# A change to a kernel

A Trainium2 kernel in raw Bass. Each change is traced through the code before it is run; then its result is given, and at the end why.

## The inputs

From the reference program:

~~~python
D_MODEL = 1024
BATCH = 1
SEQ = 256
DEPTH = 2
CONV_CH = D_MODEL // 2
CONV_WIDTH = 31
NSA_HEADS = 8
NSA_KV_HEADS = 2
HEAD_DIM = (D_MODEL // 2) // NSA_HEADS
CMP_BLOCK = 32
CMP_STRIDE = 16
CMP_HIDDEN = 256
SEL_BLOCK = 64
SEL_TOP_N = 16
WINDOW = 512
Q_BLOCK = 128
FORCE_SCORE = 1e4
SHORT_CONV_WIDTH = 3
MEM_LEN = 256
XA_HEADS = 4
XA_HEAD_DIM = D_MODEL // XA_HEADS
N_GROUPS = 4
EXPERTS_PER_GROUP = 8
N_EXPERTS = N_GROUPS * EXPERTS_PER_GROUP
EXPERT_HIDDEN = D_MODEL // 2
EXPERT_TOP_K = 2
DISPATCH_ROWS = 256
DN_ALPHA = (2 * DEPTH) ** 0.25
DN_BETA = (8 * DEPTH) ** -0.25
LN_EPS = 1e-5
NEG_INF = -1e30
KV_COLS = NSA_KV_HEADS * HEAD_DIM
EVEN_SPLIT_SIZES = (CONV_CH, CONV_CH, NSA_HEADS * HEAD_DIM, KV_COLS, KV_COLS, KV_COLS, KV_COLS, KV_COLS, KV_COLS, 3 * NSA_HEADS)
EVEN_IN_COLS = sum(EVEN_SPLIT_SIZES)
kernel_name = 'hybrid_conformer_nsa_shortconv_hmoe'
~~~

The reference program's inputs, by name, type and shape:

~~~text
x: float32 [1, 256, 1024]
mem: float32 [1, 256, 1024]
mem_wk: float32 [1024, 1024]
mem_wv: float32 [1024, 1024]
ev_w_in: float32 [1, 1024, 2328]
ev_conv_w: float32 [1, 31, 512]
ev_conv_b: float32 [1, 512]
ev_cnorm_g: float32 [1, 512]
ev_cnorm_b: float32 [1, 512]
ev_cmp_pe_k: float32 [1, 32, 64]
ev_cmp_w1_k: float32 [1, 2048, 256]
ev_cmp_w2_k: float32 [1, 256, 64]
ev_cmp_pe_v: float32 [1, 32, 64]
ev_cmp_w1_v: float32 [1, 2048, 256]
ev_cmp_w2_v: float32 [1, 256, 64]
ev_w_out: float32 [1, 1024, 1024]
od_w_in: float32 [1, 1024, 3072]
od_conv_w: float32 [1, 3, 1024]
od_w_out: float32 [1, 1024, 1024]
ln_mix_g: float32 [2, 1024]
ln_mix_b: float32 [2, 1024]
xa_wq: float32 [2, 1024, 1024]
xa_wo: float32 [2, 1024, 1024]
ln_xa_g: float32 [2, 1024]
ln_xa_b: float32 [2, 1024]
moe_wg: float32 [2, 1024, 4]
moe_bg: float32 [2, 4]
moe_we: float32 [2, 1024, 4, 8]
moe_be: float32 [2, 4, 8]
moe_w1: float32 [2, 32, 1024, 512]
moe_w3: float32 [2, 32, 1024, 512]
moe_w2: float32 [2, 32, 512, 1024]
ln_ffn_g: float32 [2, 1024]
ln_ffn_b: float32 [2, 1024]
~~~

## The kernel

This version passes the check below. Parts that the changes do not touch are left out, as marked.

~~~python
from contextlib import ExitStack
import concourse.bass as bass
from concourse import mybir
F32 = mybir.dt.float32
BF16 = mybir.dt.bfloat16
U32 = mybir.dt.uint32
I32 = mybir.dt.int32
ACT = mybir.ActivationFunctionType
ALU = mybir.AluOpType
AX = mybir.AxisListType.X
P = 128
D = 1024
S = 256
TT = S // P
KC = D // P
DEPTH = 2
CONV_CH = D // 2
CC = CONV_CH // P
TAPS = 31
PAD = TAPS - 1
HEADS = 8
HD = (D // 2) // HEADS
CMP_STRIDE = 16
NCMP = (S - 32) // CMP_STRIDE + 1
XH = 4
NG = 4
EPG = 8
NE = NG * EPG
CAP = 64
PAIRS = NE // 2
ROUNDS = S // CAP
RING = 6
ALPHA = (2 * DEPTH) ** 0.25
EPS = 1e-5
NEG = -1e30
GELU_A = 0.044715
GELU_B = 0.7978845608028654
LN_COUNT = 3 * DEPTH
C_CB, C_CG, C_CN, C_OD, C_PK, C_PV, C_ALL = 0, 4, 8, 12, 36, 52, 68
class Steps:
    def __init__(self, eng, sem):
        self.eng, self.sem, self.n = eng, sem, 0
    def mark(self, ins):
        ins.then_inc(self.sem, 1)
        self.n += 1
        return self.n
    def wait(self, n=None):
        self.eng.wait_ge(self.sem, self.n if n is None else n)
    def do(self, ins):
        self.mark(ins)
        self.wait()
def program(nc, T, out):
    ctx = ExitStack()
    with ctx:
        def sb(name, shape, dt=F32):
            return ctx.enter_context(nc.sbuf_tensor(name, shape, dt))
        def sem(name):
            return ctx.enter_context(nc.semaphore(name))
# ... lines 59 to 70 left out
        xgT = kT[:, :, :].rearrange("p a b -> p (a b)").rearrange("p (k s) -> p k s", k=KC)
# ... lines 72 to 93 left out
        zero16 = sb("zero16", [P, 512], BF16)
        half = sb("half", [P, TT])
        iota = sb("iota", [P, CAP])
# ... lines 97 to 110 left out
        ohg = sb("ohg", [P, TT, NG])
        esel = sb("esel", [P, TT, 8])
        etmp = sb("etmp", [P, TT, NG, EPG])
        e01 = sb("e01", [P, 2, TT, EPG])
        rs = sb("rs", [P, 8, TT])
        mask = sb("mask", [P, TT, NE])
        place = sb("place", [P, TT, NE + 2])
        gate = sb("gate", [P, TT, NE + 2])
        counts = sb("counts", [P, 4, PAIRS])
        rounds = sb("rounds", [P, PAIRS, 2], I32)
# ... lines 121 to 134 left out
        hid, hidT, th, u512 = carve(probT, [("n", (512,)), ("c s", (4, P)), ("n", (512,)), ("n", (512,))])
        y, comb, disp, dispg = carve(prob, [
            ("n", (D,)),
            ("n", (S,)),
            ("t e s", (TT, 2, CAP)),
            ("t e s", (TT, 2, CAP))])
# ... lines 141 to 150 left out
        banks = [ctx.enter_context(nc.psum_tensor(f"bank{i}", [P, 512], F32)) for i in range(8)]
# ... lines 152 to 189 left out
        gexp = sem("gexp")
        eexp_in = sem("eexp_in")
        eexp = sem("eexp")
        mask_ready = sem("mask_ready")
        rounds_ready = sem("rounds_ready")
# ... lines 195 to 214 left out
        main = Family("first")
# ... lines 216 to 218 left out
        bank_of, fills, rotation = {}, [0] * 8, [0]
        moe_base = []
        def slot(key):
            return ring[:, slot_of[key][0], :]
        def wait_loaded(eng, key):
            s, n = slot_of[key]
            eng.wait_ge(loaded[s], 16 * n)
        def claim(pe, key, bank=None):
            b = rotation[0] if bank is None else bank
            if bank is None:
                rotation[0] = (b + 1) % 8
            if fills[b]:
                pe.wait_ge(bank_drained[b], fills[b])
            fills[b] += 1
            bank_of[key] = (b, fills[b])
            return banks[b]
        def filled(ins, key):
            ins.then_inc(bank_filled[bank_of[key][0]], 1)
        def wait_filled(eng, key):
            b, n = bank_of[key]
            eng.wait_ge(bank_filled[b], n)
            return banks[b]
        def drained(ins, key):
            ins.then_inc(bank_drained[bank_of[key][0]], 1)
        def wait_drained(eng, key):
            b, n = bank_of[key]
            eng.wait_ge(bank_drained[b], n)
        def load_rounds(eng, pair):
            at_ = rounds[0:1, bass.ds(pair, 1), :] if not isinstance(pair, int) else rounds[0:1, pair:pair + 1, :]
            n = eng.value_load(at_[:, 0, 0:1], min_val=0, max_val=ROUNDS - 1)
            before = eng.value_load(at_[:, 0, 1:2], min_val=0, max_val=8)
            return n, before
        block = ctx.enter_context(nc.Block())
        @block.sync
        def _(sp):
            at = [0]
            def load(key, dst_view, src):
                s = at[0] % RING
                at[0] += 1
                last = slot_last[s]
                if last is not None:
                    sp.wait_ge(last[0], last[1])
                slot_uses[s] += 1
                slot_of[key] = (s, slot_uses[s])
                order.append(key)
                slot_last[s] = (weights_used, len(order))
                sp.dma_start(dst_view(ring[:, s, :]), src).then_inc(loaded[s], 16)
            def load_cols(key, w, c0, n=512):
                load(key, lambda r: r[:, 0:KC * n].rearrange("p (k n) -> p k n", k=KC),
                     w[:, c0:c0 + n].rearrange("(p k) n -> p k n", k=KC))
            def load_out(key, w, c0):
                load(key, lambda r: r.rearrange("p (k n) -> p k n", k=KC),
                     w[:, c0:c0 + 512].rearrange("(k p) n -> p k n", p=P))
# ... lines 272 to 291 left out
            PARTS = (("moe_w1", "w1_used"), ("moe_w3", "hid_done"), ("moe_w2", "y_done"))
            def expert_weights(name, L, i, j):
                w = T[name][L].rearrange("(i j) a b -> i j a b", j=2)[i, j]
                return w.rearrange("(p k) n -> p (k n)", p=P)
            for L in range(DEPTH):
# ... lines 297 to 313 left out
                moe_base.append(list(slot_uses))
                sp.wait_ge(rounds_ready, L + 1)
                with sp.Fori(1, PAIRS) as i:
                    n, before = load_rounds(sp, i - 1)
# ... lines 318 to 320 left out
                    for s in range(RING):
                        if s % 2 == 0:
                            sp.wait_ge((main.w1_used, main.hid_done, main.y_done)[s // 2], i + L * PAIRS)
                        sp.dma_start(ring[:, s, :], expert_weights(PARTS[s // 2][0], L, i, s % 2)).then_inc(loaded[s], 16)
                n, before = load_rounds(sp, PAIRS - 1)
# ... lines 326 to 336 left out
        def _(pe):
            mm = nc.tensor.matmul
            used = [0]
            def release(ins, key):
                assert order[used[0]] == key, (order[used[0]], key)
                used[0] += 1
                ins.then_inc(weights_used, 1)
            def transposed(key, src):
                for t in range(TT):
                    if key[0] == "n":
                        pe.wait_ge(n_ready, 2 * key[1] + t + 1)
                    for h in range(2):
                        ps = claim(pe, (key, t, h))
                        for k in range(4):
                            cols_ = src[:, t, :].rearrange("p (q k) -> p k q", k=KC)[:, 4 * h + k, :]
                            ins = nc.tensor.transpose(ps[:, k * P:(k + 1) * P], cols_, ident[:, :])
                        filled(ins, (key, t, h))
            def wait_xT(key):
                for t in range(TT):
                    for h in range(2):
                        wait_drained(pe, (key, t, h))
            def by_weight(key, wkey, c0, rhs, ps, last):
                w = slot(wkey)[:, 0:KC * last].rearrange("p (k n) -> p k n", k=KC)
                for k in range(KC):
                    ins = mm(ps, w[:, k, c0:c0 + P], rhs[:, k, :], start=(k == 0), stop=(k == KC - 1))
                return ins
# ... lines 363 to 375 left out
            def signal_release(key, tile):
                b, n = bank_of[tile]
                pe.wait_ge(bank_filled[b], n)
                release(pe.nop(), key)
# ... lines 380 to 497 left out
            def scores(h):
                c, r = h // 2, h % 2
                rr = slice(r * HD, (r + 1) * HD)
                kk = kT[rr, c // 2, :].rearrange("p (b k) -> p b k", b=2)
                for t in range(TT):
                    n = (t + 1) * P
                    ps = claim(pe, ("s", h, t))
                    ins = mm(ps[:, 0:2 * n], qT[rr, c, t * P:(t + 1) * P], kk[:, :, 0:n], start=True, stop=True)
                    filled(ins, ("s", h, t))
# ... lines 507 to 556 left out
            for L in range(DEPTH):
# ... lines 558 to 590 left out
                def xscores(h):
                    wait_drained(pe, ("xq", L, h))
                    ps = claim(pe, ("xs", L, h))
                    for t in range(TT):
                        for c in range(2):
                            ins = mm(ps[:, t * S:(t + 1) * S], qxT[:, 2 * h + c, t * P:(t + 1) * P],
                                     mem_kT[:, 2 * h + c, :], start=(c == 0), stop=(c == 1))
                    filled(ins, ("xs", L, h))
                def xattend(h):
                    pe.wait_ge(prob_ready, 2 * HEADS + L * XH + h + 1)
                    ps = claim(pe, ("xp", L, h))
                    for m in range(2):
                        for t in range(TT):
                            ins = nc.tensor.transpose(ps[:, (2 * m + t) * P:(2 * m + t + 1) * P],
                                                      prob[:, h % 2, t, m * P:(m + 1) * P], ident[:, :])
                    filled(ins, ("xp", L, h))
                def xweigh(h):
                    wait_drained(pe, ("xp", L, h))
                    ps = claim(pe, ("xo", L, h))
                    for c in range(2):
                        for m in range(2):
                            ins = mm(ps[:, c * S:(c + 1) * S], mem_v[:, m, (2 * h + c) * P:(2 * h + c + 1) * P],
                                     probT[:, h % 2, 0, m, :], start=(m == 0), stop=(m == 1))
                    filled(ins, ("xo", L, h))
# ... lines 615 to 624 left out
                out_projection(f"xo{L}", 3 * L + 1)
                transposed(("n", 3 * L + 1), x)
                wait_xT(("n", 3 * L + 1))
                ps = claim(pe, ("lg", L))
                for t in range(TT):
                    for k in range(KC):
                        ins = mm(ps[:, t * 64:t * 64 + NG + NE], xT[:, k, t * P:(t + 1) * P], wr[:, L, k, :],
                                 start=(k == 0), stop=(k == KC - 1))
                filled(ins, ("lg", L))
                pe.wait_ge(mask_ready, L + 1)
                ps = claim(pe, ("pos", L))
                mm(ps[:, 0:NE], tri[:, :], mask[:, 0, :], start=True, stop=True)
                mm(ps[:, NE:2 * NE], tri[:, :], mask[:, 1, :], start=True, stop=False)
                mm(ps[:, NE:2 * NE], ones[:, :], mask[:, 0, :], start=False, stop=True)
                mm(ps[:, 64:64 + NE], ones[:, :], mask[:, 0, :], start=True, stop=False)
                filled(mm(ps[:, 64:64 + NE], ones[:, :], mask[:, 1, :], start=False, stop=True), ("pos", L))
                acc = []
                for t in range(TT):
                    for h in range(2):
                        acc.append(claim(pe, ("f", 3 * L + 2, t, h), bank=2 * t + h))
                for b in range(4, 8):
                    pe.wait_ge(bank_drained[b], fills[b])
                rotation[0] = 4
                b1, b3 = banks[4:6]
                bY = banks[6:8]
                for a in acc:
                    mm(a[:, :], zero16[:, 0:P], zero16[:, :], start=True, stop=False, skip_group_check=True)
                def gather(fam, d):
                    for k in range(KC):
                        for t in range(TT):
                            src = x[:, t, :].rearrange("p (q k) -> p k q", k=KC)[:, k, :]
                            ins = mm(bY[k // 4][:, (k % 4) * P:(k % 4 + 1) * P], src, d[:, t, :, :].rearrange("p e s -> p (e s)"),
                                     start=(t == 0), stop=(t == TT - 1))
                        if k % 4 == 3:
                            ins.then_inc(fam.gather_done, 1)
                def hidden(fam, m, xg):
                    for k in range(KC):
                        for j in range(2):
                            w = ring[:, 2 * m + j, :].rearrange("p (k n) -> p k n", k=KC)
                            ins = mm((b1, b3)[m][j * CAP:(j + 1) * CAP, :], xg[:, k, j * CAP:(j + 1) * CAP], w[:, k, :],
                                     start=(k == 0), stop=(k == KC - 1))
                    ins.then_inc((fam.w1_used, fam.hid_done)[m], 1)
                def turn(fam, dg):
                    for c in range(4):
                        ins = nc.tensor.transpose(b1[:, c * P:(c + 1) * P], hid[:, :].rearrange("p (q c) -> p c q", c=4)[:, c, :], ident[:, :])
                    ins.then_inc(fam.hidT_done, 1)
                    for t in range(TT):
                        ins = nc.tensor.transpose(b3[:, t * P:(t + 1) * P], dg[:, t, :, :].rearrange("p e s -> p (e s)"), ident[:, :])
                    ins.then_inc(fam.comb_done, 1)
                def results(fam):
                    for c in range(4):
                        for h in range(2):
                            for j in range(2):
                                w = ring[:, 4 + j, :].rearrange("p (c n) -> p c n", c=4)
                                ins = mm(bY[h][j * CAP:(j + 1) * CAP, :], hidT[:, c, j * CAP:(j + 1) * CAP],
                                         w[:, c, h * 512:(h + 1) * 512], start=(c == 0), stop=(c == 3))
                    ins.then_inc(fam.y_done, 1)
                def scatter(fam, cb, yy):
                    for t in range(TT):
                        for h in range(2):
                            ins = mm(acc[2 * t + h][:, :], cb[:, t * P:(t + 1) * P], yy[:, h * 512:(h + 1) * 512],
                                     start=False, stop=False, skip_group_check=True)
                    ins.then_inc(fam.scattered, 1)
                g0 = L * (PAIRS + 1)
                for t in range(TT):
                    pe.wait_ge(x_ready, 2 * (3 * L + 1) + t + 1)
                pe.wait_ge(main.disp_built, g0 + 1)
                gather(main, disp)
                pe.wait_ge(rounds_ready, L + 1)
                with pe.Fori(0, PAIRS) as i:
                    n1 = i + (L * PAIRS + 1)
                    pe.wait_ge(main.gathered, i * 2 + 2 * (g0 + 1))
                    for m in range(2):
                        for j in range(2):
                            s = 2 * m + j
                            pe.wait_ge(loaded[s], (i + (moe_base[L][s] + 1)) * 16)
                        if m == 1:
                            pe.wait_ge(main.comb_ready, i + (g0 + 1))
                        hidden(main, m, xgT)
                    pe.wait_ge(main.y_ready, i + (g0 + 1))
                    pe.wait_ge(main.disp_built, i + (g0 + 2))
                    gather(main, disp)
                    pe.wait_ge(main.hidden_ready, n1)
                    pe.wait_ge(main.disp_gated, i + (g0 + 1))
                    turn(main, dispg)
                    scatter(main, comb, y)
                    for s in (4, 5):
                        pe.wait_ge(loaded[s], (i + (moe_base[L][s] + 1)) * 16)
                    pe.wait_ge(main.hidT_ready, n1)
                    pe.wait_ge(main.gathered, i * 2 + 2 * (g0 + 2))
                    results(main)
                    n, before = load_rounds(pe, i)
                    with pe.Fori(0, ROUNDS - 1) as q:
                        with pe.If(n > q):
                            fam = over[L]
                            k1 = before + q + 1
                            pe.wait_ge(main.y_ready, i + (g0 + 2))
                            pe.wait_ge(main.comb_ready, i + (g0 + 2))
                            pe.wait_ge(fam.disp_built, k1)
                            gather(fam, more_disp)
                            pe.wait_ge(fam.gathered, k1 * 2)
                            hidden(fam, 0, more_xgT)
                            hidden(fam, 1, more_xgT)
                            pe.wait_ge(fam.hidden_ready, k1)
                            pe.wait_ge(fam.disp_gated, k1)
                            turn(fam, more_dispg)
                            pe.wait_ge(fam.hidT_ready, k1)
                            results(fam)
                            pe.wait_ge(fam.y_ready, k1)
                            pe.wait_ge(fam.comb_ready, k1)
                            scatter(fam, more_comb, more_y)
                pe.wait_ge(main.y_ready, g0 + PAIRS + 1)
                pe.wait_ge(main.comb_ready, g0 + PAIRS + 1)
                scatter(main, comb, y)
                for t in range(TT):
# ... lines 740 to 745 left out
        def norm_dve(st, v, i):
            if i == 0:
                v.wait_ge(small_loaded, 16 * 12)
            def stats(t):
                for h in range(2):
                    key = ("f", i, t, h)
                    ps = wait_filled(v, key)
                    xx = x[:, t, h * 512:(h + 1) * 512]
                    drained(nc.vector.scalar_tensor_tensor(out=xx, in0=xx, scalar=ALPHA, in1=ps[:, :], op0=ALU.mult, op1=ALU.add), key)
                    wait_drained(v, key)
                    st.mark(nc.vector.bn_stats(out=bn[:, t, h, :], in_=xx))
                st.wait()
                nc.vector.bn_aggr(out=mv[:, t, :], in_=bn[:, t, :, :].rearrange("p a b -> p (a b)")).then_inc(ln_stats, 1)
            def plain(t):
                v.wait_ge(ln_rstd, 2 * i + t + 1)
                nc.vector.tensor_scalar(x[:, t, :], x[:, t, :], mv[:, t, 0:1], rstd[:, t, :], ALU.subtract, ALU.mult).then_inc(n_ready, 1)
            def to_xT(t):
                if i == LN_COUNT - 1:
                    return
                ps = wait_filled(v, (("n", i), t, 1))
                pv = ps[:, :].rearrange("p (k s) -> p k s", k=4)
                o = xT[:, 4:8, t * P:(t + 1) * P]
                st.do(nc.vector.tensor_tensor(o, pv, lngT[:, i, 0, 4:8].unsqueeze(2).to_broadcast([P, 4, P]), ALU.mult))
                drained(nc.vector.tensor_tensor(o, o, lngT[:, i, 1, 4:8].unsqueeze(2).to_broadcast([P, 4, P]), ALU.add), (("n", i), t, 1))
            stats(0)
            plain(0)
            if i % 3 < 2:
                to_xT(0)
                stats(1)
                plain(1)
            else:
                stats(1)
                plain(1)
                to_xT(0)
            to_xT(1)
            v.wait_ge(gb_loaded, 32 * (i + 1))
            for t in range(TT):
                if i < LN_COUNT - 1:
                    wait_filled(v, (("n", i), t, 0))
                else:
                    v.wait_ge(n_ready, 2 * i + t + 1)
                st.mark(nc.vector.tensor_tensor(x[:, t, :], x[:, t, :], gb[:, 0, :], ALU.mult))
            a = st.n
            for t in range(TT):
                st.wait(a - 1 + t)
                nc.vector.tensor_tensor(x[:, t, :], x[:, t, :], gb[:, 1, :], ALU.add).then_inc(x_ready, 1)
        def norm_act(a, i):
            for t in range(TT):
                ps = wait_filled(a, (("n", i), t, 0))
                for k in range(4):
                    ins = nc.scalar.activation(xT[:, k, t * P:(t + 1) * P], ps[:, k * P:(k + 1) * P], ACT.Identity,
                                               scale=lngT[:, i, 0, k:k + 1], bias=lngT[:, i, 1, k:k + 1])
                drained(ins, (("n", i), t, 0))
        @block.vector
        def _(v):
# ... lines 801 to 827 left out
            def compress_input(b, jh):
                tok = z[:, b, :, :].rearrange("p g (a r two) -> p r g a two", a=16, two=2)[:, :, :, :, 0]
                pos_ = cols[:, (C_PK, C_PV)[b] + 8 * jh:(C_PK, C_PV)[b] + 8 * jh + 8]
                for g in range(2):
                    ins = tt(blocks[:, b, 8 * jh:8 * jh + 8, g, 0:NCMP], tok[:, :, g, jh:jh + NCMP],
                             pos_.unsqueeze(2).to_broadcast([P, 8, NCMP]), ALU.add)
                ins.then_inc(blocks_ready, 1)
            base = st.n
            for k in range(TAPS):
                for c in range(CC):
                    w = cw[:, k * CC + c:k * CC + c + 1]
                    src = aT[:, c, k:k + S]
                    if k == 0:
                        st.mark(ts(oT[:, c, :], src, w, cols[:, C_CB + c:C_CB + c + 1], ALU.mult, ALU.add))
                        continue
                    st.wait(base + (k - 1) * CC + c + 1)
                    ins = stt(out=oT[:, c, :], in0=src, scalar=w, in1=oT[:, c, :], op0=ALU.mult, op1=ALU.add)
                    if k == TAPS - 10 and c == CC - 1:
# ... lines 846 to 859 left out
            v.wait_ge(gelu_tanh, 1)
            stt(out=hh, in0=gt, scalar=1.0, in1=hh, op0=ALU.add, op1=ALU.mult).then_inc(gelu_out, 1)
            wait_drained(v, ("v", 0))
            wait_drained(v, ("v", 1))
# ... lines 864 to 871 left out
            for c in range(CC):
                tt(aT[:, c, PAD:PAD + S], oT[:, c, :], oT[:, c, :], ALU.mult).then_inc(sq_ready, 1)
            st.wait(zeros_set)
            v.wait_ge(consts_ready, 2)
            gv = gates[:, :, :].rearrange("p t (h b) -> p t h b", b=3)
# ... lines 877 to 906 left out
            def soft_in(h, t):
                n = (t + 1) * P
                ps = wait_filled(v, ("s", h, t))
                sv = ps[:, 0:2 * n].rearrange("p (b k) -> p b k", b=2)
                dg = sv[:, :, t * P:(t + 1) * P]
                st.do(tt(dg, dg, causal[:, :].unsqueeze(1).to_broadcast([P, 2, P]), ALU.add))
                o = 32 + 8 * (h % 2) + 4 * t
                nc.vector.tensor_reduce(stat[:, o:o + 2], sv, AX, ALU.max, negate=True).then_inc(neg_max, 1)
            def soft_out(h, t):
                n = (t + 1) * P
                o = 32 + 8 * (h % 2) + 4 * t
                wait_drained(v, ("s", h, t))
                s2 = stat[:, o + 2:o + 4]
                st.do(nc.vector.reciprocal(s2, s2))
                st.do(tt(s2, s2, gv[:, t, h, 1:3], ALU.mult))
                pv = prob[:, h % 2, t, 0:2 * n].rearrange("p (b k) -> p b k", b=2)
                tt(pv, pv, s2.unsqueeze(2).to_broadcast([P, 2, n]), ALU.mult).then_inc(prob_ready, 1)
            def evac_pU(h):
                ps = wait_filled(v, ("pT", h, 1))
                drained(cp(probT[:, h % 2, :, :, P:S], ps[:, :].rearrange("p (b k q) -> p b k q", b=2, k=2)), ("pT", h, 1))
            soft_in(0, 0)
            soft_in(0, 1)
            for h in range(HEADS):
# ... lines 930 to 935 left out
                if h == 4:
                    wait_drained(v, ("cvar",))
                    st.do(nc.vector.reciprocal(scr[:, 1, :], scr[:, 0, :]))
                    for c in range(CC):
                        st.mark(tt(oT[:, c, :], oT[:, c, :], scr[:, 1, :], ALU.mult))
                    st.wait()
                    for c in range(CC):
                        ts(oT[:, c, :], oT[:, c, :], cols[:, C_CG + c:C_CG + c + 1], cols[:, C_CN + c:C_CN + c + 1],
                           ALU.mult, ALU.add).then_inc(convn_ready, 1)
                if h == 5:
                    for c in range(CC):
                        v.wait_ge(convt_ready, c + 1)
                        st.mark(stt(out=oT[:, c, :], in0=aT[:, c, PAD:PAD + S], scalar=1.0, in1=oT[:, c, :], op0=ALU.add, op1=ALU.mult))
                    st.wait()
                    for c in range(CC):
                        ts(oT[:, c, :], oT[:, c, :], 0.5, None, ALU.mult).then_inc(a_out, 1)
            for L in range(DEPTH):
                if L == 1:
# ... lines 954 to 967 left out
                def x_in(h):
                    ps = wait_filled(v, ("xs", L, h))
                    o = 32 + 8 * (h % 2)
                    nc.vector.tensor_reduce(stat[:, o:o + 2], ps[:, :].rearrange("p (t k) -> p t k", t=2), AX, ALU.max, negate=True).then_inc(neg_max, 1)
                def x_out(h):
                    o = 32 + 8 * (h % 2)
                    wait_drained(v, ("xs", L, h))
                    s2 = stat[:, o + 2:o + 4]
                    st.do(nc.vector.reciprocal(s2, s2))
                    pv = prob[:, h % 2, :, 0:S]
                    tt(pv, pv, s2.unsqueeze(2).to_broadcast([P, 2, S]), ALU.mult).then_inc(prob_ready, 1)
                x_in(0)
                for h in range(XH):
                    x_out(h)
                    if h + 1 < XH:
                        x_in(h + 1)
                    ps = wait_filled(v, ("xp", L, h))
                    drained(cp(probT[:, h % 2, 0, :, :], ps[:, :].rearrange("p (m s) -> p m s", m=2)), ("xp", L, h))
                norm_dve(st, v, 3 * L + 1)
                ps = wait_filled(v, ("lg", L))
                v.wait_ge(bias_loaded, 32)
                drained(tt(lg[:, :, :], ps[:, 0:128].rearrange("p (t n) -> p t n", t=TT)[:, :, 0:NG + NE],
                           rbias[:, L, :].unsqueeze(1).to_broadcast([P, TT, NG + NE]), ALU.add), ("lg", L))
                wait_drained(v, ("lg", L))
                st.do(cp(g8[:, :, 0:NG], lg[:, :, 0:NG]))
                for t in range(TT):
                    st.mark(nc.vector.max(top[:, t, 0, :], g8[:, t, :]))
                st.wait()
                for t in range(TT):
                    st.mark(nc.vector.max_index(topi[:, t, 0, :], top[:, t, 0, :], g8[:, t, :]))
                st.mark(ts(rs[:, 0, :], top[:, :, 0, 0], -1.0, None, ALU.mult))
                st.wait()
                cp(topf[:, :, 0, :], topi[:, :, 0, :]).then_inc(gexp_in, 1)
                v.wait_ge(gexp_in, L + 1)
# ... lines 1002 to 1004 left out
                for t in range(TT):
                    st.mark(tt(etmp[:, t, :, :], ev[:, t, :, :], ohg[:, t, :].unsqueeze(2).to_broadcast([P, NG, EPG]), ALU.mult))
                st.wait()
                for t in range(TT):
                    st.mark(nc.vector.tensor_reduce(esel[:, t, :], etmp[:, t, :, :].rearrange("p g e -> p e g"), AX, ALU.add))
                st.wait()
                for t in range(TT):
                    st.mark(nc.vector.max(top[:, t, 1, :], esel[:, t, :]))
                st.wait()
                for t in range(TT):
                    st.mark(nc.vector.max_index(topi[:, t, 1, :], top[:, t, 1, :], esel[:, t, :]))
                st.wait()
                tt(rs[:, 2, :], top[:, :, 1, 1], top[:, :, 1, 0], ALU.subtract).then_inc(eexp_in, 1)
                st.do(cp(topf[:, :, 1, :], topi[:, :, 1, :]))
                for m in range(2):
                    st.mark(tt(e01[:, m, :, :], iota[:, 0:EPG].unsqueeze(1).to_broadcast([P, TT, EPG]),
                               topf[:, :, 1, m:m + 1].to_broadcast([P, TT, EPG]), ALU.is_equal))
                st.wait()
                st.do(tt(esel[:, :, :], e01[:, 0, :, :], e01[:, 1, :, :], ALU.add))
                mk = mask[:, :, :].rearrange("p t (g e) -> p t g e", g=NG)
                for t in range(TT):
                    ins = tt(mk[:, t, :, :], ohg[:, t, :].unsqueeze(2).to_broadcast([P, NG, EPG]),
                             esel[:, t, :].unsqueeze(1).to_broadcast([P, NG, EPG]), ALU.mult)
                    if t == 0:
                        st.mark(ins)
                ins.then_inc(mask_ready, 1)
                v.wait_ge(gexp, L + 1)
                v.wait_ge(eexp, L + 1)
                st.do(ts(rs[:, 4, :], rs[:, 3, :], 1.0, None, ALU.add))
                st.do(tt(rs[:, 4, :], rs[:, 4, :], rs[:, 1, :], ALU.mult))
                st.do(nc.vector.reciprocal(rs[:, 4, :], rs[:, 4, :]))
                st.do(tt(rs[:, 5, :], rs[:, 4, :], rs[:, 3, :], ALU.mult))
                for m in range(2):
                    st.mark(tt(e01[:, m, :, :], e01[:, m, :, :], rs[:, 4 + m, :].unsqueeze(2).to_broadcast([P, TT, EPG]), ALU.mult))
                st.wait()
                v.wait_ge(mask_ready, L + 1)
                st.do(tt(esel[:, :, :], e01[:, 0, :, :], e01[:, 1, :, :], ALU.add))
                for t in range(TT):
                    st.mark(tt(gate[:, t, 0:NE].rearrange("p (g e) -> p g e", g=NG), ohg[:, t, :].unsqueeze(2).to_broadcast([P, NG, EPG]),
                               esel[:, t, :].unsqueeze(1).to_broadcast([P, NG, EPG]), ALU.mult))
                ps = wait_filled(v, ("pos", L))
                pv = ps[:, 0:2 * NE].rearrange("p (t e) -> p t e", t=TT)
                st.do(stt(out=place[:, :, 0:NE], in0=pv, scalar=1.0, in1=mask[:, :, :], op0=ALU.add, op1=ALU.mult))
                st.do(ts(place[:, :, 0:NE], place[:, :, 0:NE], -1.0, None, ALU.add))
                st.do(nc.vector.tensor_reduce(counts[:, 0, :], ps[:, 64:64 + NE].rearrange("p (i j) -> p i j", j=2), AX, ALU.max))
                drained(ts(counts[:, 1, :], counts[:, 0, :], float(CAP), None, ALU.is_gt), ("pos", L))
                wait_drained(v, ("pos", L))
                for r_ in (2, 3):
                    st.do(stt(out=counts[:, 1, :], in0=counts[:, 0, :], scalar=float(r_ * CAP), in1=counts[:, 1, :], op0=ALU.is_gt, op1=ALU.add))
                st.do(nc.vector.tensor_copy(rounds[:, :, 0], counts[:, 1, :]))
                a_, b_ = 1, 2
                for step in (1, 2, 4, 8):
                    st.mark(cp(counts[:, b_, 0:step], counts[:, a_, 0:step]))
                    st.do(tt(counts[:, b_, step:PAIRS], counts[:, a_, step:PAIRS], counts[:, a_, 0:PAIRS - step], ALU.add))
                    a_, b_ = b_, (3 if a_ == 1 else a_)
                st.mark(nc.vector.memset(rounds[:, 0, 1:2], 0))
                cp(rounds[:, 1:PAIRS, 1], counts[:, a_, 0:PAIRS - 1]).then_inc(rounds_ready, 1)
                def place_of(t_, pair):
                    return t_[:, :, bass.ds(pair * 2, 2)] if not isinstance(pair, int) else t_[:, :, 2 * pair:2 * pair + 2]
                def build(fam, d, places):
                    return tt(d, iota[:, :].unsqueeze(1).unsqueeze(1).to_broadcast([P, TT, 2, CAP]),
                              places.unsqueeze(3).to_broadcast([P, TT, 2, CAP]), ALU.is_equal).then_inc(fam.disp_built, 1)
                def weight(fam, d, dg, pair):
                    tt(dg, d, place_of(gate, pair).unsqueeze(3).to_broadcast([P, TT, 2, CAP]), ALU.mult).then_inc(fam.disp_gated, 1)
                def take(fam, xg, h):
                    cp(xg[:, 4 * h:4 * h + 4, :], banks[6 + h][:, :].rearrange("p (k s) -> p k s", k=4)).then_inc(fam.gathered, 1)
                def silu_in(fam):
                    stt(out=u512, in0=th, scalar=1.0, in1=banks[4][:, :], op0=ALU.add, op1=ALU.mult).then_inc(fam.glu_done, 1)
                def glu_out(fam):
                    stt(out=hid, in0=u512, scalar=0.5, in1=banks[5][:, :], op0=ALU.mult, op1=ALU.mult).then_inc(fam.hidden_ready, 1)
                g0 = L * (PAIRS + 1)
                st.wait()
                nc.vector.memset(comb, 0.0).then_inc(main.comb_ready, 1)
                nc.vector.memset(y, 0.0).then_inc(main.y_ready, 1)
                build(main, disp, place_of(place, 0))
                v.wait_ge(main.disp_built, g0 + 1)
                weight(main, disp, dispg, 0)
                for h in range(2):
                    v.wait_ge(main.gather_done, 2 * g0 + h + 1)
                    take(main, xgT, h)
                v.wait_ge(rounds_ready, L + 1)
                with v.Fori(0, PAIRS) as i:
                    n1 = i + (L * PAIRS + 1)
                    v.wait_ge(main.disp_gated, i + (g0 + 1))
                    v.wait_ge(main.gather_done, i * 2 + 2 * (g0 + 1))
                    build(main, disp, place_of(place, i + 1))
                    v.wait_ge(main.tanh_done, n1)
                    silu_in(main)
                    v.wait_ge(main.glu_done, n1)
                    glu_out(main)
                    for h in range(2):
                        v.wait_ge(main.gather_done, i * 2 + (2 * (g0 + 1) + h + 1))
                        take(main, xgT, h)
                    v.wait_ge(main.comb_done, n1)
                    v.wait_ge(main.disp_built, i + (g0 + 2))
                    weight(main, disp, dispg, i + 1)
                    n, before = load_rounds(v, i)
                    with v.Fori(0, ROUNDS - 1) as q:
                        with v.If(n > q):
                            fam = over[L]
                            k1 = before + q + 1
                            v.wait_ge(main.y_done, n1)
                            ts(shifted[:, :, :], place_of(place, i), round_caps[:, bass.ds(q, 1)], None, ALU.subtract).then_inc(shift_done[L], 1)
                            v.wait_ge(shift_done[L], k1)
                            build(fam, more_disp, shifted[:, :, :])
                            for h in range(2):
                                v.wait_ge(fam.gather_done, k1 * 2 - 1 + h)
                                take(fam, more_xgT, h)
                            v.wait_ge(fam.disp_built, k1)
                            weight(fam, more_disp, more_dispg, i)
                            v.wait_ge(fam.disp_gated, k1)
                            v.wait_ge(fam.tanh_done, k1)
                            silu_in(fam)
                            v.wait_ge(fam.glu_done, k1)
                            glu_out(fam)
                norm_dve(st, v, 3 * L + 2)
        @block.scalar
        def _(a):
# ... lines 1123 to 1173 left out
            def exps(h, t):
                n = (t + 1) * P
                o = 32 + 8 * (h % 2) + 4 * t
                a.wait_ge(neg_max, 2 * h + t + 1)
                if h >= 2:
                    wait_filled(a, ("pT", h - 2, t))
                ps = banks[bank_of[("s", h, t)][0]]
                act(prob[:, h % 2, t, 0:n], ps[:, 0:n], ACT.Exp, bias=stat[:, o:o + 1], accum_out=stat[:, o + 2:o + 3])
                drained(act(prob[:, h % 2, t, n:2 * n], ps[:, n:2 * n], ACT.Exp, bias=stat[:, o + 1:o + 2], accum_out=stat[:, o + 3:o + 4]), ("s", h, t))
            def evac_pT(h):
                ps = wait_filled(a, ("pT", h, 0))
                st.mark(cp(probT[:, h % 2, :, 0, 0:P], ps[:, 0:2 * P].rearrange("p (b q) -> p b q", b=2)))
                drained(cp(pcT[:, h % 2, :], ps[0:16, 2 * P:4 * P]), ("pT", h, 0))
# ... lines 1187 to 1206 left out
            for L in range(DEPTH):
# ... lines 1208 to 1219 left out
                def xexps(h):
                    o = 32 + 8 * (h % 2)
                    a.wait_ge(neg_max, 2 * HEADS + L * XH + h + 1)
                    if h >= 2:
                        wait_filled(a, ("xp", L, h - 2))
                    ps = banks[bank_of[("xs", L, h)][0]]
                    act(prob[:, h % 2, 0, 0:S], ps[:, 0:S], ACT.Exp, bias=stat[:, o:o + 1], accum_out=stat[:, o + 2:o + 3])
                    drained(act(prob[:, h % 2, 1, 0:S], ps[:, S:2 * S], ACT.Exp, bias=stat[:, o + 1:o + 2], accum_out=stat[:, o + 3:o + 4]), ("xs", L, h))
                def evac_xo(h):
                    ps = wait_filled(a, ("xo", L, h))
                    drained(cp(oT[:, 2 * h:2 * h + 2, :], ps[:, :].rearrange("p (c s) -> p c s", c=2)), ("xo", L, h))
# ... lines 1231 to 1246 left out
                def first_half(fam, n1):
                    a.wait_ge(fam.hid_done, n1)
                    act(th, banks[4][:, :], ACT.Tanh, scale=0.5).then_inc(fam.tanh_done, 1)
                def second_half(fam, n1, cb, yy, last=None):
                    a.wait_ge(fam.hidT_done, n1)
                    cp(hidT[:, :, :], banks[4][:, :].rearrange("p (c s) -> p c s", c=4)).then_inc(fam.hidT_ready, 1)
                    a.wait_ge(fam.comb_done, n1)
                    if last is not None:
                        a.wait_ge(fam.scattered, last)
                    cp(cb, banks[5][:, 0:S]).then_inc(fam.comb_ready, 1)
                    a.wait_ge(fam.y_done, n1)
                    for h in range(2):
                        ins = cp(yy[:, h * 512:(h + 1) * 512], banks[6 + h][:, :])
                    ins.then_inc(fam.y_ready, 1)
                g0 = L * (PAIRS + 1)
                a.wait_ge(rounds_ready, L + 1)
                with a.Fori(0, PAIRS) as i:
                    n1 = i + (L * PAIRS + 1)
                    first_half(main, n1)
                    second_half(main, n1, comb, y, i + (g0 + 1))
                    n, before = load_rounds(a, i)
                    with a.Fori(0, ROUNDS - 1) as q:
                        with a.If(n > q):
                            k1 = before + q + 1
                            first_half(over[L], k1)
                            second_half(over[L], k1, more_comb, more_y)
                if L + 1 < DEPTH:
                    norm_act(a, 3 * L + 2)
        @block.gpsimd
        def _(g):
# ... lines 1277 to 1282 left out
            def small(dst, src):
                g.dma_start(dst, src).then_inc(small_loaded, 16)
# ... lines 1285 to 1289 left out
            for m in range(2):
                for s, n in enumerate(("ln_mix", "ln_xa", "ln_ffn")):
                    dst = lngT[:, :, m, :].rearrange("p (l s) k -> p s l k", s=3)[:, s, :, :]
                    g.dma_start(dst, T[f"{n}_{'gb'[m]}"].rearrange("l (p k) -> p l k", k=KC)).then_inc(small_loaded, 16)
            g.dma_start(rbias[:, :, 0:NG], T["moe_bg"].unsqueeze(0).to_broadcast([P, DEPTH, NG])).then_inc(bias_loaded, 16)
            g.dma_start(rbias[:, :, NG:NG + NE], T["moe_be"].rearrange("l g e -> l (g e)").unsqueeze(0).to_broadcast([P, DEPTH, NE])).then_inc(bias_loaded, 16)
            ms(ones[:, :], 1.0)
            ms(onesc[:, :], 1.0 / CONV_CH)
# ... lines 1298 to 1312 left out
            def load_gb(i):
                n = ("ln_mix", "ln_xa", "ln_ffn")[i % 3]
                for m in range(2):
                    g.dma_start(gb[:, m, :], T[f"{n}_{'gb'[m]}"][i // 3:i // 3 + 1, :].to_broadcast([P, D])).then_inc(gb_loaded, 16)
            def norm(i):
                for t in range(TT):
                    g.wait_ge(ln_stats, 2 * i + t + 1)
                    st.do(nc.gpsimd.tensor_scalar(vare[:, t, :], mv[:, t, 1:2], EPS, None, ALU.add))
                    nc.gpsimd.tensor_tensor(rstd[:, t, :], vare[:, t, :], half[:, t:t + 1], ALU.pow).then_inc(ln_rstd, 1)
# ... lines 1322 to 1329 left out
_OUTS = [((1, S, D), "float32")]
def kernel(**inputs):
# ... lines 1332 to 1337 left out
    for name, value in inputs.items():
        a = _np.ascontiguousarray(value)
        arrays[f"in_{name}_dram"] = a
        tensors[name] = nc.dram_tensor(f"in_{name}_dram", a.shape, _mybir.dt.from_np(a.dtype), kind="ExternalInput").ap()
    shape, dtype = _OUTS[0]
    out = nc.dram_tensor("out_0_dram", shape, _mybir.dt.from_np(_np.dtype(dtype)), kind="ExternalOutput").ap()
# ... lines 1344 to 1347 left out
~~~

## The check

Each version is built for the chip and then run in the instruction-level simulator with its race detector on. The run must end, and the outputs must be finite and agree with the reference within bounds. A version can fail by a data race, a semaphore race, a deadlock, NaN or inf, wrong values, a read of memory that it has not written, or a refusal by the build. The simulator fills memory that was never written with NaN and refuses most reads of bytes that still belong to an earlier tile.

## Change 1, to the kernel above

~~~diff
--- before.py
+++ after.py
@@ -631,6 +631,13 @@
                         ins = mm(ps[:, t * 64:t * 64 + NG + NE], xT[:, k, t * P:(t + 1) * P], wr[:, L, k, :],
                                  start=(k == 0), stop=(k == KC - 1))
                 filled(ins, ("lg", L))
+                acc = []
+                for t in range(TT):
+                    for h in range(2):
+                        acc.append(claim(pe, ("f", 3 * L + 2, t, h), bank=2 * t + h))
+                for a in acc:
+                    mm(a[:, :], zero16[:, 0:P], zero16[:, :], start=True, stop=False, skip_group_check=True)
+                rotation[0] = 4
                 pe.wait_ge(mask_ready, L + 1)
                 ps = claim(pe, ("pos", L))
                 mm(ps[:, 0:NE], tri[:, :], mask[:, 0, :], start=True, stop=True)
@@ -638,17 +645,11 @@
                 mm(ps[:, NE:2 * NE], ones[:, :], mask[:, 0, :], start=False, stop=True)
                 mm(ps[:, 64:64 + NE], ones[:, :], mask[:, 0, :], start=True, stop=False)
                 filled(mm(ps[:, 64:64 + NE], ones[:, :], mask[:, 1, :], start=False, stop=True), ("pos", L))
-                acc = []
-                for t in range(TT):
-                    for h in range(2):
-                        acc.append(claim(pe, ("f", 3 * L + 2, t, h), bank=2 * t + h))
                 for b in range(4, 8):
                     pe.wait_ge(bank_drained[b], fills[b])
                 rotation[0] = 4
                 b1, b3 = banks[4:6]
                 bY = banks[6:8]
-                for a in acc:
-                    mm(a[:, :], zero16[:, 0:P], zero16[:, :], start=True, stop=False, skip_group_check=True)
                 def gather(fam, d):
                     for k in range(KC):
                         for t in range(TT):
@@ -690,7 +691,6 @@
                     pe.wait_ge(x_ready, 2 * (3 * L + 1) + t + 1)
                 pe.wait_ge(main.disp_built, g0 + 1)
                 gather(main, disp)
-                pe.wait_ge(rounds_ready, L + 1)
                 with pe.Fori(0, PAIRS) as i:
                     n1 = i + (L * PAIRS + 1)
                     pe.wait_ge(main.gathered, i * 2 + 2 * (g0 + 1))
@@ -713,6 +713,7 @@
                     pe.wait_ge(main.hidT_ready, n1)
                     pe.wait_ge(main.gathered, i * 2 + 2 * (g0 + 2))
                     results(main)
+                    pe.wait_ge(rounds_ready, L + 1)
                     n, before = load_rounds(pe, i)
                     with pe.Fori(0, ROUNDS - 1) as q:
                         with pe.If(n > q):
@@ -984,6 +985,8 @@
                     ps = wait_filled(v, ("xp", L, h))
                     drained(cp(probT[:, h % 2, 0, :, :], ps[:, :].rearrange("p (m s) -> p m s", m=2)), ("xp", L, h))
                 norm_dve(st, v, 3 * L + 1)
+                nc.vector.memset(comb, 0.0).then_inc(main.comb_ready, 1)
+                nc.vector.memset(y, 0.0).then_inc(main.y_ready, 1)
                 ps = wait_filled(v, ("lg", L))
                 v.wait_ge(bias_loaded, 32)
                 drained(tt(lg[:, :, :], ps[:, 0:128].rearrange("p (t n) -> p t n", t=TT)[:, :, 0:NG + NE],
@@ -1028,37 +1031,6 @@
                     if t == 0:
                         st.mark(ins)
                 ins.then_inc(mask_ready, 1)
-                v.wait_ge(gexp, L + 1)
-                v.wait_ge(eexp, L + 1)
-                st.do(ts(rs[:, 4, :], rs[:, 3, :], 1.0, None, ALU.add))
-                st.do(tt(rs[:, 4, :], rs[:, 4, :], rs[:, 1, :], ALU.mult))
-                st.do(nc.vector.reciprocal(rs[:, 4, :], rs[:, 4, :]))
-                st.do(tt(rs[:, 5, :], rs[:, 4, :], rs[:, 3, :], ALU.mult))
-                for m in range(2):
-                    st.mark(tt(e01[:, m, :, :], e01[:, m, :, :], rs[:, 4 + m, :].unsqueeze(2).to_broadcast([P, TT, EPG]), ALU.mult))
-                st.wait()
-                v.wait_ge(mask_ready, L + 1)
-                st.do(tt(esel[:, :, :], e01[:, 0, :, :], e01[:, 1, :, :], ALU.add))
-                for t in range(TT):
-                    st.mark(tt(gate[:, t, 0:NE].rearrange("p (g e) -> p g e", g=NG), ohg[:, t, :].unsqueeze(2).to_broadcast([P, NG, EPG]),
-                               esel[:, t, :].unsqueeze(1).to_broadcast([P, NG, EPG]), ALU.mult))
-                ps = wait_filled(v, ("pos", L))
-                pv = ps[:, 0:2 * NE].rearrange("p (t e) -> p t e", t=TT)
-                st.do(stt(out=place[:, :, 0:NE], in0=pv, scalar=1.0, in1=mask[:, :, :], op0=ALU.add, op1=ALU.mult))
-                st.do(ts(place[:, :, 0:NE], place[:, :, 0:NE], -1.0, None, ALU.add))
-                st.do(nc.vector.tensor_reduce(counts[:, 0, :], ps[:, 64:64 + NE].rearrange("p (i j) -> p i j", j=2), AX, ALU.max))
-                drained(ts(counts[:, 1, :], counts[:, 0, :], float(CAP), None, ALU.is_gt), ("pos", L))
-                wait_drained(v, ("pos", L))
-                for r_ in (2, 3):
-                    st.do(stt(out=counts[:, 1, :], in0=counts[:, 0, :], scalar=float(r_ * CAP), in1=counts[:, 1, :], op0=ALU.is_gt, op1=ALU.add))
-                st.do(nc.vector.tensor_copy(rounds[:, :, 0], counts[:, 1, :]))
-                a_, b_ = 1, 2
-                for step in (1, 2, 4, 8):
-                    st.mark(cp(counts[:, b_, 0:step], counts[:, a_, 0:step]))
-                    st.do(tt(counts[:, b_, step:PAIRS], counts[:, a_, step:PAIRS], counts[:, a_, 0:PAIRS - step], ALU.add))
-                    a_, b_ = b_, (3 if a_ == 1 else a_)
-                st.mark(nc.vector.memset(rounds[:, 0, 1:2], 0))
-                cp(rounds[:, 1:PAIRS, 1], counts[:, a_, 0:PAIRS - 1]).then_inc(rounds_ready, 1)
                 def place_of(t_, pair):
                     return t_[:, :, bass.ds(pair * 2, 2)] if not isinstance(pair, int) else t_[:, :, 2 * pair:2 * pair + 2]
                 def build(fam, d, places):
@@ -1072,16 +1044,45 @@
                     stt(out=u512, in0=th, scalar=1.0, in1=banks[4][:, :], op0=ALU.add, op1=ALU.mult).then_inc(fam.glu_done, 1)
                 def glu_out(fam):
                     stt(out=hid, in0=u512, scalar=0.5, in1=banks[5][:, :], op0=ALU.mult, op1=ALU.mult).then_inc(fam.hidden_ready, 1)
+                ps = wait_filled(v, ("pos", L))
+                pv = ps[:, 0:2 * NE].rearrange("p (t e) -> p t e", t=TT)
+                st.do(stt(out=place[:, :, 0:NE], in0=pv, scalar=1.0, in1=mask[:, :, :], op0=ALU.add, op1=ALU.mult))
+                st.do(ts(place[:, :, 0:NE], place[:, :, 0:NE], -1.0, None, ALU.add))
                 g0 = L * (PAIRS + 1)
+                build(main, disp, place_of(place, 0))
+                drained(nc.vector.tensor_reduce(counts[:, 0, :], ps[:, 64:64 + NE].rearrange("p (i j) -> p i j", j=2), AX, ALU.max), ("pos", L))
+                v.wait_ge(gexp, L + 1)
+                v.wait_ge(eexp, L + 1)
+                st.do(ts(rs[:, 4, :], rs[:, 3, :], 1.0, None, ALU.add))
+                st.do(tt(rs[:, 4, :], rs[:, 4, :], rs[:, 1, :], ALU.mult))
+                st.do(nc.vector.reciprocal(rs[:, 4, :], rs[:, 4, :]))
+                st.do(tt(rs[:, 5, :], rs[:, 4, :], rs[:, 3, :], ALU.mult))
+                for m in range(2):
+                    st.mark(tt(e01[:, m, :, :], e01[:, m, :, :], rs[:, 4 + m, :].unsqueeze(2).to_broadcast([P, TT, EPG]), ALU.mult))
                 st.wait()
-                nc.vector.memset(comb, 0.0).then_inc(main.comb_ready, 1)
-                nc.vector.memset(y, 0.0).then_inc(main.y_ready, 1)
-                build(main, disp, place_of(place, 0))
+                v.wait_ge(mask_ready, L + 1)
+                st.do(tt(esel[:, :, :], e01[:, 0, :, :], e01[:, 1, :, :], ALU.add))
+                for t in range(TT):
+                    st.mark(tt(gate[:, t, 0:NE].rearrange("p (g e) -> p g e", g=NG), ohg[:, t, :].unsqueeze(2).to_broadcast([P, NG, EPG]),
+                               esel[:, t, :].unsqueeze(1).to_broadcast([P, NG, EPG]), ALU.mult))
+                st.wait()
                 v.wait_ge(main.disp_built, g0 + 1)
                 weight(main, disp, dispg, 0)
                 for h in range(2):
                     v.wait_ge(main.gather_done, 2 * g0 + h + 1)
                     take(main, xgT, h)
+                wait_drained(v, ("pos", L))
+                st.do(ts(counts[:, 1, :], counts[:, 0, :], float(CAP), None, ALU.is_gt))
+                for r_ in (2, 3):
+                    st.do(stt(out=counts[:, 1, :], in0=counts[:, 0, :], scalar=float(r_ * CAP), in1=counts[:, 1, :], op0=ALU.is_gt, op1=ALU.add))
+                st.do(nc.vector.tensor_copy(rounds[:, :, 0], counts[:, 1, :]))
+                a_, b_ = 1, 2
+                for step in (1, 2, 4, 8):
+                    st.mark(cp(counts[:, b_, 0:step], counts[:, a_, 0:step]))
+                    st.do(tt(counts[:, b_, step:PAIRS], counts[:, a_, step:PAIRS], counts[:, a_, 0:PAIRS - step], ALU.add))
+                    a_, b_ = b_, (3 if a_ == 1 else a_)
+                st.mark(nc.vector.memset(rounds[:, 0, 1:2], 0))
+                cp(rounds[:, 1:PAIRS, 1], counts[:, a_, 0:PAIRS - 1]).then_inc(rounds_ready, 1)
                 v.wait_ge(rounds_ready, L + 1)
                 with v.Fori(0, PAIRS) as i:
                     n1 = i + (L * PAIRS + 1)
@@ -1259,11 +1260,11 @@
                         ins = cp(yy[:, h * 512:(h + 1) * 512], banks[6 + h][:, :])
                     ins.then_inc(fam.y_ready, 1)
                 g0 = L * (PAIRS + 1)
-                a.wait_ge(rounds_ready, L + 1)
                 with a.Fori(0, PAIRS) as i:
                     n1 = i + (L * PAIRS + 1)
                     first_half(main, n1)
                     second_half(main, n1, comb, y, i + (g0 + 1))
+                    a.wait_ge(rounds_ready, L + 1)
                     n, before = load_rounds(a, i)
                     with a.Fori(0, ROUNDS - 1) as q:
                         with a.If(n > q):
~~~

### Trace

1. Hunks in order.
   - PE: four claims on banks 0-3 and the zero matmuls move ahead of the `mask_ready` wait; `rotation[0] = 4` is added before `pos`.
   - PE: the old copies of those lines go.
   - PE: the `rounds_ready` wait moves from before `Fori` to just before `load_rounds` inside it.
   - Vector: memsets of `comb` and `y` move to just after `norm_dve(3L+1)`.
   - Vector: the gate arithmetic and counts leave their old place. The new order is `place`, `build`, counts reduce (drains `pos`), gates, `weight`, `take`, round counts, `rounds_ready`.
   - ACT: the `rounds_ready` wait moves inside the loop, before `load_rounds`.

2. Can the early claims block? `claim` waits for `bank_drained[b] >= fills[b]`. Earlier tenants of banks 0-3 can be `f`, `n` or `lg` tiles. `f` and the odd `n` halves drain in `norm_dve`, the even halves in `norm_act`, and `lg` in the vector add after `norm_dve`. None of these needs `pos` or a later PE instruction, so the claims end.

3. `pos` then takes bank 4, and rotation goes to 5 and back to 4. The loop over banks 4-7 waits for the `pos` drain. The vector gets there with: wait for `pos`, two `place` operations, `build`, then `drained(tensor_reduce(...))`. No wait on `gather_done` stands before the drain, so there is no cycle. Counts still match, one fill and one drain. Both PSUM readers come before or at the drain: the `place` stt is closed by `st.do`, and the reduce carries the increment. `hidden` cannot overwrite bank 4 early.

4. Do open zero groups in banks 0-3 disturb `pos`? The Trainium skill's PSUM page says `first_mm` clears bits only in its own 2 KiB bank, over the quadrants written. Bank 4 is separate, and scatters into banks 0-3 still follow the zero matmuls in matmul order.

5. Are `comb` and `y` free at the earlier memset? They are carved from `prob`. The last `prob` readers are the `xattend` transposes, and the vector has waited for `xp` of all four heads, which follows `prob_ready`, itself after the ACT drains. In layer 1 the old scatter reads and ACT copies are also behind layer 0's `f` fills. Counters: layer 0 gives 1 + 16 = 17 increments of `comb_ready`, and layer 1's memset makes 18 = g0 + 1 with g0 = 17. ACT's first copy waits for `scattered >= g0 + 1`, behind PE's waits on both memsets.

6. `mask` is now read by the `place` stt before the vector's own `mask_ready` wait. It is ordered through PE: `mask_ready` reaches L+1, PE multiplies, `pos` fills, the vector waits. `place` is complete before `build`.

7. Gates: both `gexp` and `eexp` waits stay ahead of `rs[:, 3]` and `rs[:, 1]`. The `mask_ready` wait stays before `esel` is overwritten. `st.wait()` follows both gate writes, and `disp_built >= g0 + 1` precedes `weight`. So `gate` and `disp` are finished when `dispg` is formed.

8. `counts[:, 0]` is written by an instruction outside `st`; its completion is the `pos` drain. `wait_drained(v, ("pos", L))` stands right before the first read, and each later `counts` result is waited for through an `st.do` before it is read. The unwaited `rounds[:, 0, 1:2]` memset has a disjoint destination and stays ahead of the final `cp` that signals.

9. Hang check on trip 0. The vector's `take` needs `gather_done` 2g0+1 and 2g0+2; PE gathers after `x_ready` and `disp_built`, neither behind `rounds_ready`. PE runs `hidden` for m=0, then waits `comb_ready` (memset done), hidden m=1, `y_ready`, then `disp_built >= g0 + 2`. The vector supplies that in its loop after publishing `rounds`, which waits for nothing further from PE. SP's pair 1 loads also wait only for `rounds_ready`. Pair 0's loads lie in omitted lines; SP's program is not altered.

10. Trip 7 and trip 15: PE and ACT find `rounds_ready` already at L+1, and every `load_rounds` stays after its wait. Could layer 1 rewrite `rounds` early? The write has moved later, behind layer 0's scatters and the next attention, so no ordering is lost.

11. ACT without its early wait: `first_half` writes `th` in `probT` after `hid_done`, behind PE's `xweigh` reads and `pos` drain. `hidT` follows `hidT_done`. In the expert loop, bank 4 is read by ACT only after `hidden` and by the vector only after `tanh_done`.

12. New names: `build`, `place_of` and `g0` are defined before first use, and `acc` exists before `scatter`. Operands and shapes are unchanged.

13. Riskiest new access: `hidden` writing bank 4 after the relocated `pos` tile, closed by the reduce's drain and the loop over banks 4-7. No fault follows from the printed lines; the forecast is a pass, the residual risk being in omitted lines.

Verdict before the run: it passes the check (chance of passing: 88 in 100).

### Result

The version passed the check.

## Why change 1 passed

A near version deadlocked:

~~~text
DeadlockException: Deadlock detected!
simulate(): machine quiescent with 23 timeline(s) still parked — deadlock:
  core 0 I-103: parked on SemWait { wait: SyncWait { sync_type: semaphore, id: 161, ant_name: Some("rounds_ready"), wait_mode: sem_ge_imm, wait_value: Some(1), wait_reg: None }, receive_overhead_ns: 0 }
  core 0 I-1299: parked on SemWait { wait: SyncWait { sync_type: semaphore, id: 119, ant_name: Some("bank_drained4"), wait_mode: sem_ge_imm, wait_value: Some(14), wait_reg: None }, receive_overhead_ns: 12 }
[cut]
~~~

From that version to this one:

~~~diff
--- before.py
+++ after.py
@@ -1051,4 +1051,5 @@
                 g0 = L * (PAIRS + 1)
                 build(main, disp, place_of(place, 0))
+                drained(nc.vector.tensor_reduce(counts[:, 0, :], ps[:, 64:64 + NE].rearrange("p (i j) -> p i j", j=2), AX, ALU.max), ("pos", L))
                 v.wait_ge(gexp, L + 1)
                 v.wait_ge(eexp, L + 1)
@@ -1071,7 +1072,6 @@
                     v.wait_ge(main.gather_done, 2 * g0 + h + 1)
                     take(main, xgT, h)
-                st.do(nc.vector.tensor_reduce(counts[:, 0, :], ps[:, 64:64 + NE].rearrange("p (i j) -> p i j", j=2), AX, ALU.max))
-                drained(ts(counts[:, 1, :], counts[:, 0, :], float(CAP), None, ALU.is_gt), ("pos", L))
                 wait_drained(v, ("pos", L))
+                st.do(ts(counts[:, 1, :], counts[:, 0, :], float(CAP), None, ALU.is_gt))
                 for r_ in (2, 3):
                     st.do(stt(out=counts[:, 1, :], in0=counts[:, 0, :], scalar=float(r_ * CAP), in1=counts[:, 1, :], op0=ALU.is_gt, op1=ALU.add))
~~~

The riskiest place is the release of PSUM bank 4. After `pos`, the tensor queue runs `for b in range(4, 8): pe.wait_ge(bank_drained[b], fills[b])` and only then gathers. The vector queue now waits for `gather_done` inside the `take` loop before it computes the round counts. So the `pos` drain must come before that wait. It does: `drained(nc.vector.tensor_reduce(counts[:, 0, :], ...), ("pos", L))` follows the first `build` directly, and the bank's earlier reader, the first `place` operation, is already complete through `st.do`.

In the near version the reduce and the draining `ts(counts[:, 1, :], ...)` stood after `take`. The message shows an instruction parked on `bank_drained4 >= 14`, likely that loop on the tensor queue. No gather could be issued, so `gather_done` never rose, the vector queue stayed before its drain, and `rounds_ready` was never signalled; the message shows a waiter for value 1, so layer 0. The parked `gather_done` wait itself is not in the printed part of the message.

The rule comes from the code: each queue runs in order, and a drain placed behind a wait on work that the other queue issues only after waiting for that same drain closes a cycle.

The trace in hindsight. The forecast was right. Step 3 decided it: it put the drain before any wait on `gather_done`, the exact order the near version broke. Step 8 closes the other half, the drain wait before `counts[:, 0]` is read. Step 9 then follows the remaining chain of waits in trip 0. The counter values in step 5 recount correctly: 1 + 16 = 17, then 18 for layer 1. One sentence of step 9 is false: SP's pair 1 loads do not wait only for `rounds_ready`, since the printed loop also waits for `main.w1_used`, `main.hid_done` and `main.y_done` at `i + L * PAIRS`. The forecast stands, because PE raises all three in trip 0 without waiting for pair 1's weights. Steps 5, 9 and 11 rest partly on left-out lines: the body of `carve`, whose calls on `prob` and `probT` are printed, the sync engine's pair 0 loads and the vector lines around attention. The pass settles those doubts for the simulator; a chip run is not run.

To carry over. When a vector block that drains a PSUM bank is moved past a wait on tensor work, check that the tensor queue does not wait for that same drain before issuing that work.
